# A change to a kernel

A Trainium2 kernel in Tile for eight cores. Each change is traced through the code before it is run; then its result is given, and at the end why.

## The inputs

From the reference program:

~~~python
D_MODEL = 1024
BATCH = 1
SEQ = 512
DEPTH = 1
GRID_W = 64
CTX_LEN = 256
RET_HEADS = 4
RET_QK_DIM = 256
RET_V_DIM = 512
RET_CHUNK = 128
CONV_DIM = D_MODEL
CONV_WIDTH = 31
D_FF = 2816
ROPE_BASE = 10000.0
EPS = 1e-6
N_MOD = 9
RET_QK_W = RET_HEADS * RET_QK_DIM
RET_V_W = RET_HEADS * RET_V_DIM
K0 = RET_QK_W
V0 = 2 * RET_QK_W
G0 = V0 + RET_V_W
C0 = G0 + RET_V_W
GA0 = C0 + 2 * CONV_DIM
GB0 = GA0 + D_MODEL
IN_WIDTH = GB0 + D_MODEL
IN_SPLITS = (K0, V0, G0, C0, GA0, GB0)
kernel_name = 'hybrid_retention_conformer_dit'
F32 = jnp.float32
_first_inputs = setup_float32
_narrow_inputs = setup_float32
~~~

The reference program's inputs, by name, type and shape, before any split over the cores:

~~~text
x: bfloat16 [1, 512, 1024]
c: bfloat16 [1, 1024]
ctx: bfloat16 [1, 256, 1024]
c_ctx: bfloat16 [1024]
w_mod: bfloat16 [1, 1024, 9216]
b_mod: bfloat16 [1, 9216]
norm_ffn1: bfloat16 [1, 1024]
w_ffn1_in: bfloat16 [1, 1024, 5632]
w_ffn1_out: bfloat16 [1, 2816, 1024]
norm_mix: bfloat16 [1, 1024]
w_in: bfloat16 [1, 1024, 10240]
ret_decay_f: bfloat16 [1, 4]
ret_decay_b: bfloat16 [1, 4]
ret_gn_w: bfloat16 [1, 2048]
w_ret_out: bfloat16 [1, 2048, 1024]
conv_w: bfloat16 [1, 31, 1024]
conv_b: bfloat16 [1, 1024]
conv_ln_w: bfloat16 [1, 1024]
conv_ln_b: bfloat16 [1, 1024]
w_conv_out: bfloat16 [1, 1024, 1024]
w_out: bfloat16 [1, 1024, 1024]
norm_ffn2: bfloat16 [1, 1024]
w_ffn2_in: bfloat16 [1, 1024, 5632]
w_ffn2_out: bfloat16 [1, 2816, 1024]
final_norm: bfloat16 [1024]
~~~

## The kernel

This version passes the check below.

~~~python
import numpy as np
from concourse import mybir
import concourse.bass as bass
BF = mybir.dt.bfloat16
F32 = mybir.dt.float32
ACT = mybir.ActivationFunctionType
OP = mybir.AluOpType
AX = mybir.AxisListType
EPS = 1e-6
G8 = [list(range(8))]
SZ = (128, 128, 96)
LNEXP = "natural_log_exp_and_others"
SILU = "silu_and_others"
CC, CA, CB = 0, 1, 2
def input_shard_spec():
    e = ("core_a", "core_b", "hbm")
    return {
        "c": (None, e), "c_ctx": (e,), "w_mod": (None, e, None), "ctx": (None, e, None),
        "conv_b": (None, e), "conv_ln_w": (None, e), "conv_ln_b": (None, e),
        "ret_gn_w": (None, e), "conv_w": (None, None, e),
        "w_ffn1_out": (None, e, None), "w_ffn2_out": (None, e, None), "w_out": (None, e, None),
        "w_ret_out": (None, None, e), "w_conv_out": (None, None, e),
    }
def kernel(tc, ins, outs):
    nc = tc.nc
    out = outs[0]
    ds = bass.ds
    import ml_dtypes
    bf = ml_dtypes.bfloat16
    inv = 10000.0 ** (-np.arange(0, 128, 2, dtype=np.float64) / 128.0)
    p64 = np.arange(128) % 64
    sgn = np.where(np.arange(128) < 64, -1.0, 1.0)[:, None]
    ar = np.arange(8)[None, :] * inv[p64][:, None]
    ac = np.arange(64)[None, :] * inv[p64][:, None]
    rope = np.concatenate([np.cos(ar), np.cos(ac), sgn * np.sin(ar), sgn * np.sin(ac)], axis=1).astype(np.float32)
    rope_d = nc.inline_tensor(rope, name="rope_tab")
    cst = np.zeros((128, 192), np.float32)
    cst[:, 0:128] = np.eye(128)
    for j in range(2):
        for p in range(128):
            cst[p, 128 + j * 32 + j * 16 + p % 16] = 1.0
    cst_d = nc.inline_tensor(cst.astype(bf), name="cst_tab")
    sel = np.zeros((8, 8, 128), np.float32)
    for r in range(8):
        hh = r // 2
        sel[r, 2 * hh: 2 * hh + 2, :] = 1.0 / 512
    sel_d = nc.inline_tensor(sel.astype(bf), name="sel_tab")
    import contextlib
    st = contextlib.ExitStack()
    with st:
        wp = st.enter_context(tc.sbuf_pool(name="w", bufs=1))
        ap = st.enter_context(tc.sbuf_pool(name="a", bufs=1))
        tp_ = st.enter_context(tc.sbuf_pool(name="tmp", bufs=1))
        pp = st.enter_context(tc.psum_pool(name="ps", bufs=8))
        class TP:
            def tile(self, shape, dt, name, bufs=None):
                if bufs is not None:
                    return tp_.tile(shape, dt, name=name, bufs=bufs)
                if shape[-1] <= 32 and len(shape) == 2:
                    return tp_.tile(shape, dt, name=name, tag="tt", bufs=6)
                if dt == F32:
                    return tp_.tile(shape, dt, name=name, tag="tf", bufs=8)
                return tp_.tile(shape, dt, name=name, tag="tb", bufs=8)
        tp = TP()
        def psum():
            return pp.tile([128, 512], F32, name="ps")
        def psum_bf():
            return pp.tile([128, 1024], BF, name="psb", tag="ps")
        U1 = ap.tile([128, 3, 8, 8, 32], BF, name="U1")
        RX1 = ap.tile([128, 3, 8, 256], BF, name="RX1")
        U2 = ap.tile([128, 3, 8, 8, 32], BF, name="U2")
        WM = ap.tile([128, 8192], BF, name="WM")
        SM = ap.tile([128, 6144], BF, name="SM")
        wm0 = ap.tile([128, 2048], BF, name="wm0")
        MG0 = ap.tile([128, 8, 32], F32, name="MG0")
        MG1 = ap.tile([128, 8, 112], F32, name="MG1")
        wk = wp.tile([128, 8, 256], BF, name="wk")
        wv = wp.tile([128, 8, 256], BF, name="wv")
        def view(t, o, n, f32=False):
            a = t[:]
            if len(a.shape) == 5:
                a = a.rearrange("p a b c d -> p (a b c d)")
            elif len(a.shape) == 4:
                a = a.rearrange("p a b c -> p (a b c)")
            elif len(a.shape) == 3:
                a = a.rearrange("p a b -> p (a b)")
            a = a[:, o:o + n]
            return a.bitcast(F32) if f32 else a
        wm1 = WM[:, 0:7168]
        dtmp = view(WM, 0, 6144, True)
        OG = view(WM, 0, 8192).rearrange("p (r j f) -> p r j f", r=8, j=2)
        YC = view(U1, 0, 4096).rearrange("p (r f) -> p r f", r=8)
        SG = view(U1, 4096, 2048)[0:8].rearrange("p (a f) -> p a f", a=4)
        SL = view(RX1, 0, 2048)[0:8].rearrange("p (a f) -> p a f", a=4)
        RXw = view(RX1, 2048, 4096).rearrange("p (c r f) -> p c r f", c=2, r=8)
        U3 = U2[:, 0:2]
        FO = view(WM, 0, 8192)[0:64].rearrange("p (r d) -> p r d", r=8)
        xc = view(SM, 0, 1024)[0:32]
        xab = view(SM, 1024, 1024)[0:64]
        xn = view(SM, 4352, 1536, True).rearrange("p (c k i) -> p c k i", c=3, k=8)
        m1 = view(SM, 5888, 224, True).rearrange("p (a b) -> p a b", b=2)
        P = view(SM, 0, 3072).rearrange("p (k f) -> p k f", k=6)
        oT = view(SM, 3072, 1024).rearrange("p (j f) -> p j f", j=2)
        rgs = view(SM, 4096, 1024).rearrange("p (j f) -> p j f", j=2)
        yv = view(SM, 5120, 1024, True)
        st.enter_context(tc.manual_schedule())
        ccol = wp.tile([128, 2], BF, name="ccol")
        cstt = wp.tile([128, 192], BF, name="cstt")
        ident = cstt[:, 0:128]
        for i in range(2):
            nc.sync.dma_start(out=wm0[:, i * 1024:(i + 1) * 1024], in_=ins["w_mod"][0, :, i * 1024:(i + 1) * 1024])
        nc.scalar.dma_start(out=ccol[:, 0:1], in_=ins["c"][0, :].rearrange("(a b) -> a b", b=1))
        nc.scalar.dma_start(out=ccol[:, 1:2], in_=ins["c_ctx"][:].rearrange("(a b) -> a b", b=1))
        nc.sync.dma_start(out=xc, in_=ins["ctx"][0])
        nc.scalar.dma_start(out=cstt[:], in_=cst_d[:])
        nc.scalar.preload_act_table_set(SILU)
        def r128(t):
            return t.rearrange("(a b) -> a b", b=128)
        bm = ins["b_mod"][0, :]
        rows0 = wp.tile([24, 128], BF, name="rows0")
        rows1 = wp.tile([108, 128], BF, name="rows1")
        nc.gpsimd.dma_start(out=rows0[0:16, :], in_=r128(bm[0:2048]))
        nc.gpsimd.dma_start(out=rows0[16:24, :], in_=r128(ins["norm_ffn1"][0, :]))
        dec = wp.tile([128, 2, 4], BF, name="dec")
        nc.gpsimd.dma_start(out=dec[:, 0, :], in_=ins["ret_decay_f"][0:1, :].to_broadcast([128, 4]))
        nc.gpsimd.dma_start(out=dec[:, 1, :], in_=ins["ret_decay_b"][0:1, :].to_broadcast([128, 4]))
        pid = nc.partition_id()
        hd = pid // 2
        bulk = []
        def big(eng, out_, in_, depth=2):
            i = eng.dma_start(out=out_, in_=in_)
            if len(bulk) >= depth:
                tc.add_manual_dep(i.ins, bulk[-depth].ins.name, mybir.DependencyInfo(mybir.DependencyClass.Sync, mybir.DependencyReason.DATA), reason="few loads in flight")
            bulk.append(i)
        for t in range(2):
            nc.sync.dma_start(out=xab[t * 32:(t + 1) * 32, :], in_=ins["x"][0, ds(pid * 32 + t * 256, 32), :])
        def load_in(nm):
            w = wp.tile([128, 8, 2, 352], BF, name=nm, tag="ffn_in")
            src = ins[nm][0].rearrange("(k p) f -> p k f", p=128)
            for m in range(2):
                for kh in range(2):
                    big(nc.sync, w[:, kh * 4:kh * 4 + 4, m, :], src[:, kh * 4:kh * 4 + 4, ds(pid * 352 + m * 2816, 352)])
            return w
        def load_out(nm):
            w = wp.tile([128, 3, 1024], BF, name=nm, tag="ffn_out")
            big(nc.sync, w[:, 0:2, :], ins[nm][0, 0:256, :].rearrange("(t p) d -> p t d", p=128))
            nc.sync.dma_start(out=w[0:96, 2, :], in_=ins[nm][0, 256:352, :])
            return w
        w1i = load_in("w_ffn1_in")
        cc_ctx = tc.collective(replica_groups=G8, sems=29, shared_outs=[MG0[:], MG1[:], U1[:], RX1[:], U2[:], WM[:], wk[:], wv[:]])
        cc = cc_ctx.__enter__()
        semi = [0]
        def bcast(dst, src, pat, **kw):
            s = cc.sems[semi[0]]
            semi[0] += 1
            cc.remote_dma_broadcast_einops(dst, src, remote_sem=s, **{("rearrange" if "S" in pat.split("->")[0] else "repeat"): pat}, **kw)
            cc.wait_inc(s, 16, acquire=[dst])
        AG = "R p f -> S p R f"
        w1o = load_out("w_ffn1_out")
        for i in range(4):
            big(nc.sync, wm1[:, i * 1792:(i + 1) * 1792], ins["w_mod"][0, :, 2048 + i * 1792:2048 + (i + 1) * 1792])
        win = ins["w_in"][0].rearrange("(k p) f -> p k f", p=128)
        def load_win(nm, off, n, w=None):
            w = w or wp.tile([128, 8, n], BF, name=nm)
            big(nc.sync, w[:], win[:, :, ds(off, n)])
            return w
        load_win("wk", hd * 256 + 1024, 256, wk)
        load_win("wv", pid * 256 + 2048, 256, wv)
        wq = load_win("wq", hd * 256, 256)
        wca = load_win("wca", pid * 128 + 6144, 128)
        wcg = load_win("wcg", pid * 128 + 7168, 128)
        wrg = load_win("wrg", pid * 256 + 4096, 256)
        wga = load_win("wga", pid * 128 + 8192, 128)
        wgb = load_win("wgb", pid * 128 + 9216, 128)
        wro = wp.tile([128, 16, 128], BF, name="wro")
        big(nc.sync, wro[:], ins["w_ret_out"][0].rearrange("(k p) f -> p k f", p=128))
        wco = wp.tile([128, 8, 128], BF, name="wco")
        big(nc.sync, wco[:], ins["w_conv_out"][0].rearrange("(k p) f -> p k f", p=128))
        wo = wp.tile([128, 1024], BF, name="wo")
        big(nc.sync, wo[:], ins["w_out"][0])
        epsb = wp.tile([128, 1], F32, name="epsb")
        nc.vector.memset(epsb[:], EPS)
        lnq = wp.tile([128, 1], F32, name="lnq")
        nc.vector.memset(lnq[:], float(np.log(1.0 / 16)))
        ones1 = wp.tile([128, 1], BF, name="ones1")
        nc.vector.memset(ones1[:], 1.0)
        onesm = wp.tile([128, 128], BF, name="onesm")
        nc.vector.memset(onesm[:], 1.0 / 1024)
        cf = wp.tile([128, 2], F32, name="cf")
        nc.scalar.activation(cf[:], ccol[:], ACT.Silu)
        nc.scalar.preload_act_table_set(LNEXP)
        cs = wp.tile([128, 4], BF, name="cs")
        nc.vector.tensor_copy(cs[:, 0:2], cf[:])
        nc.vector.tensor_sub(cs[:, 2:4], cf[:], cs[:, 0:2])
        pcol0 = psum_bf()
        nc.tensor.transpose(pcol0[:, 0:24], rows0[:], cstt[0:24, 0:24])
        col0 = wp.tile([128, 24], F32, name="col0")
        nc.vector.tensor_scalar(col0[:, 0:16], pcol0[:, 0:16], 0.125, None, op0=OP.mult)
        nc.vector.tensor_scalar(col0[:, 8:16], col0[:, 8:16], 0.125, None, op0=OP.add)
        nc.vector.tensor_copy(col0[:, 16:24], pcol0[:, 16:24])
        pm = psum()
        for b in range(16):
            nc.tensor.matmul(pm[:, 4 * b:4 * b + 4], wm0[:, b * 128:(b + 1) * 128], cs[:], start=True, stop=True)
        m0 = wp.tile([128, 16, 2], F32, name="m0")
        pmv = pm[:, 0:64].rearrange("p (b v) -> p b v", v=4)
        nc.vector.tensor_add(m0[:], pmv[:, :, 0:2], col0[:, 0:16].unsqueeze(2).to_broadcast([128, 16, 2]))
        nc.vector.tensor_add(m0[:], pmv[:, :, 2:4], m0[:])
        bcast(MG0[:], m0[:].rearrange("p a b -> p (a b)"), AG)
        h = ap.tile([128, 3, 8, 32], F32, name="h")
        def hc(c):
            return h[:, c]
        def flat(a):
            return a.rearrange("p k i -> p (k i)")
        px2 = psum_bf()
        for k in range(8):
            nc.tensor.transpose(px2[:, k * 64:(k + 1) * 64], xab[:, k * 128:(k + 1) * 128], cstt[0:64, 0:64])
        for c in (CA, CB):
            nc.vector.tensor_copy(hc(c), px2[:, 0:512].rearrange("p (k c i) -> p c k i", k=8, c=2)[:, c - 1])
        px = psum_bf()
        for k in range(8):
            nc.tensor.transpose(px[:, k * 32:(k + 1) * 32], xc[:, k * 128:(k + 1) * 128], cstt[0:32, 0:32])
        def square(c):
            sq = tp.tile([128, 256], BF, name="sq")
            nc.scalar.activation(sq[:], flat(hc(c)), ACT.Square)
            return sq
        def stat_mm(sq):
            p = psum()
            for k in range(8):
                nc.tensor.matmul(p[:, 0:32], onesm[:], sq[:, k * 32:(k + 1) * 32], start=(k == 0), stop=(k == 7))
            return p
        def rstd(p):
            rb = tp.tile([128, 32], F32, name="rb")
            nc.scalar.activation(rb[:], p[:, 0:32], ACT.Ln, bias=epsb[:])
            nc.scalar.activation(rb[:], rb[:], ACT.Exp, scale=-0.5)
            return rb
        def bk(a):
            return a.unsqueeze(2).to_broadcast([128, 8, 32])
        def bi(rb):
            return rb[:].unsqueeze(1).to_broadcast([128, 8, 32])
        def shift_send(t, sh, dst):
            ub = tp.tile([128, 8, 32], BF, name="ub")
            nc.vector.tensor_add(ub[:], t, bk(sh))
            bcast(dst.rearrange("p r k i -> p r (k i)"), flat(ub[:]), AG)
        rs = {c: rstd(stat_mm(square(c))) for c in (CA, CB)}
        nc.vector.tensor_mul(xn[:, CA], hc(CA), bi(rs[CA]))
        MS = wp.tile([128, 32], F32, name="MS")
        nc.vector.tensor_reduce(MS[:], MG0[:].rearrange("p r f -> p f r"), axis=AX.X, op=OP.add)
        MSv = MS[:].rearrange("p (m k v) -> p m k v", m=2, v=2)
        A1 = wp.tile([128, 2, 8], F32, name="A1")
        for c in (CA, CB, CC):
            v = 1 if c == CC else 0
            if c == CC:
                nc.vector.tensor_copy(flat(hc(CC)), px[:, 0:256])
                rC = rstd(stat_mm(square(CC)))
                nc.vector.tensor_mul(xn[:, CC], hc(CC), bi(rC))
            if c == CB:
                nc.vector.tensor_mul(xn[:, CB], hc(CB), bi(rs[CB]))
            else:
                nc.vector.tensor_mul(A1[:, v, :], MSv[:, 1, :, v], col0[:, 16:24])
            nc.vector.tensor_mul(xn[:, c], xn[:, c], bk(A1[:, v, :]))
            shift_send(xn[:, c], MSv[:, 0, :, v], U1[:, c])
        lg = wp.tile([128, 2], F32, name="lg")
        dsel = wp.tile([128, 2, 1], F32, name="dsel")
        nc.vector.tensor_copy(dsel[:], dec[:, :, ds(hd, 1)])
        dflat = dsel[:].rearrange("p a b -> p (a b)")
        dabs = wp.tile([128, 2], F32, name="dabs")
        lgn = wp.tile([128, 2], F32, name="lgn")
        b1 = wp.tile([128, 2], F32, name="b1")
        nc.scalar.activation(dabs[:], dflat, ACT.Abs)
        nc.scalar.activation(dabs[:], dabs[:], ACT.Exp, scale=-1.0)
        nc.scalar.activation(dabs[:], dabs[:], ACT.Ln, bias=1.0)
        nc.vector.scalar_tensor_tensor(lg[:], dflat, 0.0, dabs[:], op0=OP.min, op1=OP.subtract)
        nc.vector.tensor_scalar(lgn[:], lg[:], -1.0, None, op0=OP.mult)
        nc.vector.scalar_tensor_tensor(b1[:, 0:1], lg[:, 0:1], 512.0, lnq[:], op0=OP.mult, op1=OP.add)
        nc.vector.scalar_tensor_tensor(b1[:, 1:2], lg[:, 1:2], 256.0, lnq[:], op0=OP.mult, op1=OP.add)
        nc.scalar.preload_act_table_set(SILU)
        ROW = {}
        pos = [0]
        def addrow(nm, src, n):
            ROW[nm] = pos[0]
            nc.gpsimd.dma_start(out=rows1[pos[0]:pos[0] + n, :], in_=src)
            pos[0] += n
        addrow("bm1", r128(bm[2048:9216]), 56)
        addrow("nm", r128(ins["norm_mix"][0, :]), 8)
        addrow("n2", r128(ins["norm_ffn2"][0, :]), 8)
        addrow("cw", ins["conv_w"][0, :, :], 31)
        addrow("cb", r128(ins["conv_b"][0, :]), 1)
        addrow("lw", r128(ins["conv_ln_w"][0, :]), 1)
        addrow("lb", r128(ins["conv_ln_b"][0, :]), 1)
        addrow("gn", r128(ins["ret_gn_w"][0, :]), 2)
        rope_t = wp.tile([128, 144], F32, name="rope_t")
        nc.gpsimd.dma_start(out=rope_t[:], in_=rope_d[:])
        selg = wp.tile([8, 128], BF, name="selg")
        nc.gpsimd.dma_start(out=selg[:], in_=sel_d[ds(pid, 1)].rearrange("r a b -> (r a) b"))
        fnw = wp.tile([32, 1024], BF, name="fnw")
        nc.gpsimd.dma_start(out=fnw[:], in_=ins["final_norm"][:].unsqueeze(0).to_broadcast([32, 1024]))
        def ffn_in(U, wi, c, tiles=False, fill=None):
            hb = tp.tile([128, 3, 256], BF, name="hid", bufs=3)
            for t in range(3):
                sz = SZ[t]
                ps = psum()
                for m in range(2):
                    for k in range(8):
                        nc.tensor.matmul(ps[:sz, m * 256:(m + 1) * 256], wi[:, k, m, t * 128:t * 128 + sz], U[:, :, k, :], start=(k == 0), stop=(k == 7))
                sa = tp.tile([128, 256], F32, name="sa")
                nc.scalar.activation(sa[:sz], ps[:sz, 0:256], ACT.Silu)
                if tiles:
                    v3 = "p (r j q) -> p r j q"
                    nc.vector.tensor_mul(hb[:sz, t, :].rearrange("p (j r q) -> p r j q", j=2, r=8), ps[:sz, 256:512].rearrange(v3, r=8, j=2), sa[:sz].rearrange(v3, r=8, j=2))
                else:
                    nc.vector.tensor_mul(hb[:sz, t, :], ps[:sz, 256:512], sa[:sz])
                if fill:
                    fill[t]()
            return hb
        def evac_split(pb, ps, d0, i):
            src = ps[:].rearrange("p (k s i) -> p k s i", k=2, s=8)
            dst = pb[:].rearrange("p s k i -> p k s i")[:, d0:d0 + 2]
            if i % 2 == 0:
                nc.scalar.copy(dst, src)
            else:
                nc.vector.tensor_copy(dst, src)
        A2A = "R p S f -> S p R f"
        def send_parts(pb, RX):
            bcast(RX, pb[:].rearrange("p s k i -> p s (k i)"), A2A)
        def ffn_out(wo_, hb, RX):
            pb = tp.tile([128, 8, 8, 32], BF, name="pb", bufs=2)
            for i in range(4):
                ps = psum()
                for d in range(2):
                    for t in range(3):
                        nc.tensor.matmul(ps[:, d * 256:(d + 1) * 256], wo_[:SZ[t], t, (2 * i + d) * 128:(2 * i + d + 1) * 128], hb[:SZ[t], t, :], start=(t == 0), stop=(t == 2))
                evac_split(pb, ps, 2 * i, i)
            send_parts(pb, RX)
        def part_sum(RX):
            p = psum()
            for r in range(8):
                nc.tensor.matmul(p[:, 0:256], ident, RX[:, r, :], start=(r == 0), stop=(r == 7))
            return p[:, 0:256].rearrange("p (k i) -> p k i", k=8)
        def resid(c, p, g):
            t = tp.tile([128, 8, 32], F32, name="rs")
            nc.vector.tensor_mul(t[:], p, bk(g))
            nc.vector.tensor_add(hc(c), hc(c), t[:])
        hbA = ffn_in(U1[:, CA], w1i, CA)
        hbB = ffn_in(U1[:, CB], w1i, CB)
        pcol = psum_bf()
        nc.tensor.transpose(pcol[:, 0:108], rows1[:], cstt[0:108, 0:108])
        col = wp.tile([128, 108], F32, name="col")
        nc.vector.tensor_copy(col[:], pcol[:, 0:108])
        nc.vector.tensor_scalar(col[:, 0:56], col[:, 0:56], 0.125, None, op0=OP.mult)
        for o in (16, 40):
            nc.vector.tensor_scalar(col[:, o:o + 8], col[:, o:o + 8], 0.125, None, op0=OP.add)
        def C(nm, i=0, n=1):
            return col[:, ROW[nm] + i:ROW[nm] + i + n]
        pm2 = psum()
        for b in range(56):
            nc.tensor.matmul(pm2[:, 4 * b:4 * b + 4], wm1[:, b * 128:(b + 1) * 128], cs[:], start=True, stop=True)
        pmv2 = pm2[:, 0:224].rearrange("p (b v) -> p b v", v=4)
        nc.vector.tensor_add(m1, pmv2[:, :, 0:2], col[:, 0:56].unsqueeze(2).to_broadcast([128, 56, 2]))
        nc.vector.tensor_add(m1, pmv2[:, :, 2:4], m1)
        bcast(MG1[:], m1.rearrange("p a b -> p (a b)"), AG)
        ffn_out(w1o, hbA, RX1[:, CA])
        MY = wp.tile([128, 56, 2], F32, name="MY")
        G1h = wp.tile([128, 2, 8], F32, name="G1h")
        A2 = wp.tile([128, 2, 8], F32, name="A2")
        SH2 = wp.tile([128, 2, 8], F32, name="SH2")
        A3 = wp.tile([128, 8], F32, name="A3")
        G3h = wp.tile([128, 8], F32, name="G3h")
        def mod_vectors():
            nc.vector.tensor_reduce(MY[:].rearrange("p i b -> p (i b)"), MG1[:].rearrange("p r f -> p f r"), axis=AX.X, op=OP.add)
            for v in range(2):
                nc.vector.tensor_scalar(G1h[:, v, :], MY[:, 0:8, v], 0.5, None, op0=OP.mult)
                nc.vector.tensor_copy(SH2[:, v, :], MY[:, 8:16, v])
                nc.vector.tensor_mul(A2[:, v, :], MY[:, 16:24, v], C("nm", 0, 8))
            nc.vector.tensor_mul(A3[:], MY[:, 40:48, 0], C("n2", 0, 8))
            nc.vector.tensor_scalar(G3h[:], MY[:, 48:56, 0], 0.5, None, op0=OP.mult)
        def sum_resid(c, RX, g):
            resid(c, part_sum(RX), g)
            return square(c)
        def norm_send(c, sq, A, sh, dst):
            p = stat_mm(sq)
            t = tp.tile([128, 8, 32], F32, name="ha")
            nc.vector.tensor_mul(t[:], hc(c), bk(A))
            nc.vector.tensor_mul(t[:], t[:], bi(rstd(p)))
            shift_send(t[:], sh, dst)
        def sr1(c):
            return sum_resid(c, RX1[:, c], G1h[:, 1 if c == CC else 0, :])
        def ns1(c, sq):
            v = 1 if c == CC else 0
            norm_send(c, sq, A2[:, v, :], SH2[:, v, :], U2[:, c])
        it, t1, e1, e2 = dtmp[:, 0:896], dtmp[:, 896:1792], dtmp[:, 1792:2432], dtmp[:, 2432:3072]
        nc.gpsimd.iota(it, [[1, 896]], base=-384, channel_multiplier=-1, allow_small_or_imprecise_dtypes=True)
        DS = wp.tile([128, 896], F32, name="DS")
        DC = wp.tile([128, 640], F32, name="DC")
        G3B = ap.tile([128, 1024], F32, name="G3B")
        def g3_rows():
            gh = wp.tile([128, 8], BF, name="gh")
            gl = wp.tile([128, 8], F32, name="gl")
            nc.vector.tensor_copy(gh[:], G3h[:])
            nc.vector.tensor_sub(gl[:], G3h[:], gh[:])
            ones_b = wp.tile([128, 128], BF, name="ones_b")
            nc.vector.memset(ones_b[:], 1.0)
            ghf = wp.tile([128, 8], F32, name="ghf")
            nc.vector.tensor_copy(ghf[:], gh[:])
            for hf in range(2):
                dg = tp.tile([128, 2, 4, 128], BF, name="dg", bufs=2)
                for k in range(4):
                    nc.vector.tensor_scalar(dg[:, 0, k, :], ident, ghf[:, hf * 4 + k:hf * 4 + k + 1], None, op0=OP.mult)
                    nc.vector.tensor_scalar(dg[:, 1, k, :], ident, gl[:, hf * 4 + k:hf * 4 + k + 1], None, op0=OP.mult)
                keep["dg%d" % hf] = dg
            keep["ob"] = ones_b
        def g3_mm():
            for hf in range(2):
                p = psum()
                for a in range(2):
                    nc.tensor.matmul(p[:], keep["ob"][:], keep["dg%d" % hf][:, a].rearrange("p k f -> p (k f)"), start=(a == 0), stop=(a == 1))
                nc.scalar.copy(G3B[:, hf * 512:(hf + 1) * 512], p[:])
        cdiag = wp.tile([128, 31, 128], BF, name="cdiag")
        def diag(a, b):
            for j in range(a, b):
                nc.vector.tensor_scalar(cdiag[:, j, :], ident, C("cw", j), None, op0=OP.mult)
        keep = {}
        def fill_c0():
            diag(0, 12)
            mod_vectors()
        def fill_c1():
            keep["A"] = sr1(CA)
        def fill_c2():
            nc.scalar.preload_act_table_set(LNEXP)
            ns1(CA, keep["A"])
        hbC = ffn_in(U1[:, CC], w1i, CC, fill=[fill_c0, fill_c1, fill_c2])
        ffn_out(w1o, hbB, RX1[:, CB])
        diag(12, 31)
        ffn_out(w1o, hbC, RX1[:, CC])
        kT = ap.tile([128, 2, 768], BF, name="kT")
        qT = ap.tile([128, 2, 512], BF, name="qT")
        V = ap.tile([128, 6, 256], BF, name="V")
        yp = ap.tile([128, 544], BF, name="yp")
        nc.vector.memset(yp[:, 0:15], 0.0)
        nc.vector.memset(yp[:, 527:544], 0.0)
        def proj(w, j, c, p=None):
            if p is None:
                p = psum()[:, 0:256]
            for k in range(8):
                nc.tensor.matmul(p, w[:, k, j * 128:(j + 1) * 128], U2[:, c, :, k, :], start=(k == 0), stop=(k == 7))
            return p
        def tokens(c):
            uc = tp.tile([128, 8, 256], BF, name="uc", bufs=1)
            nc.vector.tensor_copy(uc[:].rearrange("p k (r i) -> p r k i", r=8), U2[:, c])
            return uc
        def vproj(c, j, uc):
            p = psum()
            for k in range(8):
                nc.tensor.matmul(p[:, 0:256], uc[:, k, j * 128:(j + 1) * 128], wv[:, k, :], start=(k == 0), stop=(k == 7))
            t = 4 + j if c == CC else 2 * (c - 1) + j
            nc.scalar.copy(V[:, t, :], p[:, 0:256])
        def rope_evac(p, dst, part, c0):
            cos = rope_t[:, 0:8] if part == 0 else rope_t[:, 8:72]
            sin = rope_t[:, 72:80] if part == 0 else rope_t[:, 80:144]
            if part == 0:
                cos, sin = cos[:, c0 // 64:c0 // 64 + 4], sin[:, c0 // 64:c0 // 64 + 4]
            sw = tp.tile([128, 256], F32, name="sw")
            nc.scalar.copy(sw[0:64, :], p[64:128, :])
            nc.scalar.copy(sw[64:128, :], p[0:64, :])
            ta = tp.tile([128, 256], F32, name="ta")
            def v3(a):
                return a.rearrange("p (r c) -> p r c", c=64)
            def bc(tab):
                if part == 0:
                    return tab.unsqueeze(2).to_broadcast([128, 4, 64])
                return tab.unsqueeze(1).to_broadcast([128, 4, 64])
            nc.vector.tensor_mul(v3(ta[:]), v3(p), bc(cos))
            nc.gpsimd.tensor_mul(v3(sw[:]), v3(sw[:]), bc(sin))
            return ta, sw, dst
        def rope_add(r):
            nc.vector.tensor_add(r[2], r[0][:], r[1][:])
        def sigm(dst, src):
            nc.scalar.activation(dst, src, ACT.Tanh, scale=0.5)
            nc.vector.tensor_scalar(dst, dst, 0.5, 0.5, op0=OP.mult, op1=OP.add)
        def c0_(c):
            return (c - 1) * 256
        def cv_proj(c):
            p = psum()
            pa_ = proj(wca, 0, c, p[:, 0:256])
            pg_ = proj(wcg, 0, c, p[:, 256:512])
            return p
        def cv_evac(c, p):
            sg = tp.tile([128, 256], F32, name="sg")
            sigm(sg[:], p[:, 256:512])
            nc.vector.tensor_mul(yp[:, 15 + c0_(c):271 + c0_(c)], p[:, 0:256], sg[:])
        def rproj(w, d, j, c):
            return rope_evac(proj(w, j, c), d[:, j, c0_(c):c0_(c) + 256], j, c0_(c))
        ucA = tokens(CA)
        r1 = rproj(wk, kT, 0, CA)
        sqB = sr1(CB)
        r2 = rproj(wk, kT, 1, CA)
        rope_add(r1)
        r1 = rproj(wq, qT, 0, CA)
        ns1(CB, sqB)
        rope_add(r2)
        r2 = rproj(wq, qT, 1, CA)
        rope_add(r1)
        vproj(CA, 0, ucA)
        sqC = sr1(CC)
        vproj(CA, 1, ucA)
        rope_add(r2)
        rgA = [proj(wrg, 0, CA)]
        ns1(CC, sqC)
        nc.vector.tensor_scalar(t1, it, lgn[:, 1:2], None, op0=OP.mult)
        nc.vector.scalar_tensor_tensor(t1, it, lg[:, 0:1], t1, op0=OP.mult, op1=OP.min)
        nc.scalar.activation(DS[:], t1, ACT.Exp, bias=lnq[:])
        nc.scalar.activation(e1, it[:, 0:640], ACT.Exp, bias=b1[:, 0:1], scale=lg[:, 0:1])
        nc.scalar.activation(e2, it[:, 0:640], ACT.Exp, bias=b1[:, 1:2], scale=lgn[:, 1:2])
        nc.scalar.preload_act_table_set(SILU)
        rgA.append(proj(wrg, 1, CA))
        pcA = cv_proj(CA)
        nc.gpsimd.tensor_add(DC[:], e1, e2)
        w2i = load_in("w_ffn2_in")
        w2o = load_out("w_ffn2_out")
        RX2 = [view(w_, 0, 2048).rearrange("p (j f) -> p j f", j=2) for w_ in (wk, wv)]
        gaS = ap.tile([128, 512], BF, name="gaS")
        gbS = ap.tile([128, 512], BF, name="gbS")
        def scores(c):
            c0 = c0_(c)
            for kt in range(6):
                p = psum()
                for j in range(2):
                    nc.tensor.matmul(p[:, 0:256], kT[:, j, kt * 128:(kt + 1) * 128], qT[:, j, c0:c0 + 256], start=(j == 0), stop=(j == 1))
                if kt < 4:
                    tab = DS[:, 384 - kt * 128 + c0:640 - kt * 128 + c0]
                else:
                    tab = DC[:, 128 - (kt - 4) * 128 + c0:384 - (kt - 4) * 128 + c0]
                nc.vector.tensor_mul(P[:, kt, c0:c0 + 256], p[:, 0:256], tab)
        def pv(c):
            c0 = c0_(c)
            sqs = []
            for j in range(2):
                p = psum()
                for kt in range(6):
                    nc.tensor.matmul(p[:, 0:256], V[:, kt, j * 128:(j + 1) * 128], P[:, kt, c0:c0 + 256], start=(kt == 0), stop=(kt == 5))
                nc.vector.tensor_copy(oT[:, j, c0:c0 + 256], p[:, 0:256])
                sq = tp.tile([128, 256], BF, name="sq")
                nc.scalar.activation(sq[:], p[:, 0:256], ACT.Square)
                sqs.append((oT[:, j, c0:c0 + 256], sq[:]))
            return sqs
        def conv(c):
            c0 = c0_(c)
            pc = psum()
            for j in range(31):
                nc.tensor.matmul(pc[:, 0:256], cdiag[:, j, :], yp[:, j + c0:j + c0 + 256], start=(j == 0), stop=(j == 30))
            nc.scalar.activation(yv[:, c0:c0 + 256], pc[:, 0:256], ACT.Identity, bias=C("cb"))
            yb16 = tp.tile([128, 256], BF, name="yb16")
            nc.vector.tensor_copy(yb16[:], yv[:, c0:c0 + 256])
            sq = tp.tile([128, 256], BF, name="sq")
            nc.scalar.activation(sq[:], yv[:, c0:c0 + 256], ACT.Square)
            return [(yb16[:], sq[:])]
        def stats(srcs, c, Sd):
            c0 = c0_(c)
            stt = tp.tile([1, 4, 256], BF, name="stt", bufs=2)
            p1 = psum()
            p2 = psum()
            nn = len(srcs)
            for i, (b16, sq) in enumerate(srcs):
                nc.tensor.matmul(p1[0:1, 0:256], ones1[:], b16, start=(i == 0), stop=(i == nn - 1))
                nc.tensor.matmul(p2[0:1, 0:256], ones1[:], sq, start=(i == 0), stop=(i == nn - 1))
            for a, p in ((0, p1), (2, p2)):
                nc.scalar.copy(stt[:, a, :], p[0:1, 0:256])
                nc.vector.tensor_sub(stt[:, a + 1, :], p[0:1, 0:256], stt[:, a, :])
            bcast(Sd[:, :, c0:c0 + 256], stt[:], "R p a f -> S (R p) a f")
        def mean_var(Sd, c, sl):
            c0 = c0_(c)
            p1 = psum()
            p2 = psum()
            for p, o in ((p1, 0), (p2, 2)):
                for a in range(2):
                    nc.tensor.matmul(p[:, 0:256], sl, Sd[:, o + a, c0:c0 + 256], start=(a == 0), stop=(a == 1))
            va = tp.tile([128, 256], F32, name="va")
            nc.scalar.activation(va[:], p1[:, 0:256], ACT.Square)
            nc.vector.tensor_sub(va[:], p2[:, 0:256], va[:])
            nc.vector.tensor_scalar(va[:], va[:], 0.0, EPS, op0=OP.max, op1=OP.add)
            nc.scalar.activation(va[:], va[:], ACT.Ln)
            nc.scalar.activation(va[:], va[:], ACT.Exp, scale=-0.5)
            return p1[:, 0:256], va[:]
        def rg_gate(c, ps=None):
            c0 = c0_(c)
            for j in range(2):
                p = ps[j] if ps else proj(wrg, j, c)
                rgf = tp.tile([128, 256], F32, name="rgf")
                nc.scalar.activation(rgf[:], p, ACT.Silu)
                nc.vector.tensor_scalar(rgs[:, j, c0:c0 + 256], rgf[:], C("gn", j), None, op0=OP.mult)
        def gab(c):
            c0 = c0_(c)
            sigm(gaS[:, c0:c0 + 256], proj(wga, 0, c))
            sigm(gbS[:, c0:c0 + 256], proj(wgb, 0, c))
        def gn_send(mv, c):
            c0 = c0_(c)
            mu, rs = mv
            ob = tp.tile([128, 2, 256], BF, name="ob", bufs=2)
            for j in range(2):
                on = tp.tile([128, 256], F32, name="on")
                nc.vector.tensor_sub(on[:], oT[:, j, c0:c0 + 256], mu)
                nc.vector.tensor_mul(on[:], on[:], rs)
                nc.vector.tensor_mul(ob[:, j, :], on[:], rgs[:, j, c0:c0 + 256])
            bcast(OG[:, :, :, c0:c0 + 256], ob[:], "R p j f -> S p R j f")
        def conv_norm(mv, c):
            c0 = c0_(c)
            mu, rs = mv
            yn = tp.tile([128, 256], F32, name="yn")
            nc.vector.tensor_sub(yn[:], yv[:, c0:c0 + 256], mu)
            nc.vector.tensor_mul(yn[:], yn[:], rs)
            return yn
        def conv_send(yn, c):
            c0 = c0_(c)
            yb = tp.tile([128, 256], BF, name="yb")
            nc.scalar.activation(yb[:], yn[:], ACT.Silu, scale=C("lw"), bias=C("lb"))
            bcast(YC[:, :, c0:c0 + 256], yb[:], AG)
        def hsplit(c, src):
            hi = tp.tile([128, 8, 32], BF, name="hhi", bufs=2)
            lo = tp.tile([128, 8, 32], BF, name="hlo", bufs=2)
            nc.vector.tensor_copy(hi[:], src)
            nc.vector.tensor_sub(lo[:], src, hi[:])
            return hi, lo
        def merge(c):
            c0 = c0_(c)
            py = psum()
            pyr, pyc = py[:, 0:256], py[:, 256:512]
            for k in range(8):
                nc.tensor.matmul(pyc, wco[:, k, :], YC[:, k, c0:c0 + 256], start=(k == 0), stop=(k == 7))
            mb = tp.tile([128, 256], F32, name="mb")
            nc.vector.tensor_mul(mb[:], pyc, gbS[:, c0:c0 + 256])
            i = 0
            for j in range(2):
                for r in range(8):
                    nc.tensor.matmul(pyr, wro[:, r * 2 + j, :], OG[:, r, j, c0:c0 + 256], start=(i == 0), stop=(i == 15))
                    i += 1
            ma = tp.tile([128, 256], F32, name="ma")
            nc.vector.tensor_mul(ma[:], pyr, gaS[:, c0:c0 + 256])
            mbf = tp.tile([128, 256], BF, name="mbf")
            nc.vector.tensor_add(mbf[:], ma[:], mb[:])
            pb = tp.tile([128, 8, 8, 32], BF, name="pb", bufs=2)
            for i in range(4):
                ps = psum()
                for d in range(2):
                    nc.tensor.matmul(ps[:, d * 256:(d + 1) * 256], wo[:, (2 * i + d) * 128:(2 * i + d + 1) * 128], mbf[:], start=True, stop=True)
                for d in range(2):
                    k = 2 * i + d
                    src = ps[:, d * 256:(d + 1) * 256].rearrange("p (s i) -> p s i", s=8)
                    if k % 2 == 0:
                        nc.scalar.mul(pb[:, :, k, :], src, MY[:, 24 + k, 0:1])
                    else:
                        nc.vector.tensor_scalar(pb[:, :, k, :], src, MY[:, 24 + k, 0:1], None, op0=OP.mult)
            send_parts(pb, RXw[:, c - 1])
        rg_gate(CA, rgA)
        cv_evac(CA, pcA)
        pcB = cv_proj(CB)
        cv_evac(CB, pcB)
        r1 = rproj(wk, kT, 0, CB)
        g3_rows()
        r2 = rproj(wk, kT, 1, CB)
        rope_add(r1)
        ucB = tokens(CB)
        r1 = rproj(wq, qT, 0, CB)
        rope_add(r2)
        r2 = rproj(wq, qT, 1, CB)
        rope_add(r1)
        vproj(CB, 0, ucB)
        vproj(CB, 1, ucB)
        rope_add(r2)
        def sum3(c, hl):
            p = psum()
            for a in range(2):
                nc.tensor.matmul(p[:, 0:256], ident, hl[a][:].rearrange("p k i -> p (k i)"), start=(a == 0), stop=False)
            for r in range(8):
                nc.tensor.matmul(p[:, 0:256], ident, RXw[:, c - 1, r, :], start=False, stop=(r == 7))
            return p
        def norm3(c, p):
            pv_ = p[:, 0:256].rearrange("p (k i) -> p k i", k=8)
            sq = tp.tile([128, 256], BF, name="sq")
            nc.scalar.activation(sq[:], p[:, 0:256], ACT.Square)
            pm_ = stat_mm(sq)
            t = tp.tile([128, 8, 32], F32, name="ha")
            nc.vector.tensor_mul(t[:], pv_, bk(A3[:]))
            nc.vector.tensor_mul(t[:], t[:], bi(rstd(pm_)))
            shift_send(t[:], MY[:, 32:40, 0], U3[:, c - 1])
        def ffn2_out(hb, c):
            for j in range(2):
                pt = tp.tile([128, 1024], BF, name="pt", bufs=2)
                for hf in range(2):
                    ps = psum()
                    for t in range(3):
                        nc.tensor.matmul(ps[:], hb[:SZ[t], t, j * 128:(j + 1) * 128], w2o[:SZ[t], t, hf * 512:(hf + 1) * 512], start=(t == 0), stop=(t == 2))
                    nc.vector.tensor_mul(pt[:, hf * 512:(hf + 1) * 512], ps[:], G3B[:, hf * 512:(hf + 1) * 512])
                bcast(RX2[c - 1][:, j, :], pt[:], "R (S q) f -> S (R q) f", sizes={"q": 16})
        def ystart(hl):
            ys = []
            for hf in range(2):
                y = psum()
                for k in range(4):
                    for a in range(2):
                        nc.tensor.matmul(y[0:32, k * 128:(k + 1) * 128], hl[a][:, hf * 4 + k, :], ident, start=(k == 0 and a == 0), stop=False, skip_group_check=True)
                ys.append(y)
            return ys
        def final(ys, c):
            for hf in range(2):
                for j in range(2):
                    nc.tensor.matmul(ys[hf][0:32, :], cstt[:, 128 + j * 32:160 + j * 32], RX2[c - 1][:, j, hf * 512:(hf + 1) * 512], start=False, stop=(j == 1), skip_group_check=True)
            s2 = tp.tile([32, 4], F32, name="s2")
            jk = tp.tile([32, 512], BF, name="jk", bufs=1)
            nc.scalar.activation(jk[:], ys[0][0:32, :], ACT.Square, accum_out=s2[:, 0:1])
            nc.scalar.activation(jk[:], ys[1][0:32, :], ACT.Square, accum_out=s2[:, 1:2])
            nc.vector.tensor_add(s2[:, 2:3], s2[:, 0:1], s2[:, 1:2])
            nc.scalar.activation(s2[:, 3:4], s2[:, 2:3], ACT.Ln, bias=epsb[0:32, :], scale=1.0 / 1024)
            nc.scalar.activation(s2[:, 3:4], s2[:, 3:4], ACT.Exp, scale=-0.5)
            yo = tp.tile([32, 1024], BF, name="yo", bufs=1)
            for hf in range(2):
                nc.vector.scalar_tensor_tensor(yo[:, hf * 512:(hf + 1) * 512], ys[hf][0:32, :], s2[:, 3:4], fnw[:, hf * 512:(hf + 1) * 512], op0=OP.mult, op1=OP.mult)
            p0 = (c - 1) * 32
            bcast(FO[p0:p0 + 32], yo[:], AG)
            nc.sync.dma_start(out=out[0].rearrange("(c r p) d -> c p r d", c=2, r=8)[c - 1], in_=FO[p0:p0 + 32])
        csA = conv(CA)
        ucC = tokens(CC)
        pk = [proj(wk, j, CC) for j in range(2)]
        g3_mm()
        stats(csA, CA, SL)
        for j in range(2):
            nc.scalar.copy(kT[:, j, 512:768], pk[j])
        vproj(CC, 0, ucC)
        vproj(CC, 1, ucC)
        hlA = hsplit(CA, hc(CA))
        hlB = hsplit(CB, hc(CB))
        scores(CA)
        pga = proj(wga, 0, CA)
        osA = pv(CA)
        sigm(gaS[:, 0:256], pga)
        pgb = proj(wgb, 0, CA)
        sigm(gbS[:, 0:256], pgb)
        stats(osA, CA, SG)
        nc.scalar.preload_act_table_set(LNEXP)
        scores(CB)
        ynA = conv_norm(mean_var(SL, CA, onesm[0:8, :]), CA)
        osB = pv(CB)
        mvA = mean_var(SG, CA, selg[:])
        gn_send(mvA, CA)
        nc.scalar.preload_act_table_set(SILU)
        conv_send(ynA, CA)
        stats(osB, CB, SG)
        rg_gate(CB)
        nc.scalar.preload_act_table_set(LNEXP)
        csB = conv(CB)
        mvB = mean_var(SG, CB, selg[:])
        gn_send(mvB, CB)
        stats(csB, CB, SL)
        merge(CA)
        pga = proj(wga, 0, CB)
        pgb = proj(wgb, 0, CB)
        ynB = conv_norm(mean_var(SL, CB, onesm[0:8, :]), CB)
        nc.scalar.preload_act_table_set(SILU)
        conv_send(ynB, CB)
        sigm(gaS[:, 256:512], pga)
        sigm(gbS[:, 256:512], pgb)
        nc.scalar.preload_act_table_set(LNEXP)
        merge(CB)
        p3 = sum3(CA, hlA)
        norm3(CA, p3)
        hlA = hsplit(CA, p3[:, 0:256].rearrange("p (k i) -> p k i", k=8))
        p3 = sum3(CB, hlB)
        norm3(CB, p3)
        hlB = hsplit(CB, p3[:, 0:256].rearrange("p (k i) -> p k i", k=8))
        nc.scalar.preload_act_table_set(SILU)
        h2A = ffn_in(U3[:, 0], w2i, CA, tiles=True)
        ffn2_out(h2A, CA)
        yA = ystart(hlA)
        def fill_1():
            nc.scalar.preload_act_table_set(LNEXP)
            final(yA, CA)
            nc.scalar.preload_act_table_set(SILU)
        def nothing():
            pass
        h2B = ffn_in(U3[:, 1], w2i, CB, tiles=True, fill=[nothing, fill_1, nothing])
        nc.scalar.preload_act_table_set(LNEXP)
        ffn2_out(h2B, CB)
        yB = ystart(hlB)
        final(yB, CB)
        cc_ctx.__exit__(None, None, None)
~~~

## The check

Each version is built for the chip and then run in the instruction-level simulator with its race detector on. The run must end, and the outputs must be finite and agree with the reference within bounds. A version can fail by a data race, a semaphore race, a deadlock, NaN or inf, wrong values, a read of memory that it has not written, or a refusal by the build. The simulator fills memory that was never written with NaN and refuses most reads of bytes that still belong to an earlier tile. Tile gives a tile its slot at its first write; tiles of one tag take their slots in the order in which the code first writes them, while other ready work may be reordered; a deadlock over slots is found when the kernel is built.

## Change 1, to the kernel above

~~~diff
--- before.py
+++ after.py
@@ -53,7 +53,9 @@
         tp_ = st.enter_context(tc.sbuf_pool(name="tmp", bufs=1))
         pp = st.enter_context(tc.psum_pool(name="ps", bufs=8))
         class TP:
-            def tile(self, shape, dt, name, bufs=None):
+            def tile(self, shape, dt, name, bufs=None, tag=None):
+                if tag is not None:
+                    return tp_.tile(shape, dt, name=name, tag=tag, bufs=bufs)
                 if bufs is not None:
                     return tp_.tile(shape, dt, name=name, bufs=bufs)
                 if shape[-1] <= 32 and len(shape) == 2:
@@ -323,7 +325,7 @@
         def send_parts(pb, RX):
             bcast(RX, pb[:].rearrange("p s k i -> p s (k i)"), A2A)
         def ffn_out(wo_, hb, RX):
-            pb = tp.tile([128, 8, 8, 32], BF, name="pb", bufs=2)
+            pb = tp.tile([128, 8, 8, 32], BF, name="pb", tag="pb", bufs=2)
             for i in range(4):
                 ps = psum()
                 for d in range(2):
@@ -402,7 +404,7 @@
             ghf = wp.tile([128, 8], F32, name="ghf")
             nc.vector.tensor_copy(ghf[:], gh[:])
             for hf in range(2):
-                dg = tp.tile([128, 2, 4, 128], BF, name="dg", bufs=2)
+                dg = tp.tile([128, 2, 4, 128], BF, name="dg", tag="pt", bufs=2)
                 for k in range(4):
                     nc.vector.tensor_scalar(dg[:, 0, k, :], ident, ghf[:, hf * 4 + k:hf * 4 + k + 1], None, op0=OP.mult)
                     nc.vector.tensor_scalar(dg[:, 1, k, :], ident, gl[:, hf * 4 + k:hf * 4 + k + 1], None, op0=OP.mult)
@@ -444,7 +446,7 @@
                 nc.tensor.matmul(p, w[:, k, j * 128:(j + 1) * 128], U2[:, c, :, k, :], start=(k == 0), stop=(k == 7))
             return p
         def tokens(c):
-            uc = tp.tile([128, 8, 256], BF, name="uc", bufs=1)
+            uc = tp.tile([128, 8, 256], BF, name="uc", tag="pb", bufs=2)
             nc.vector.tensor_copy(uc[:].rearrange("p k (r i) -> p r k i", r=8), U2[:, c])
             return uc
         def vproj(c, j, uc):
@@ -595,11 +597,10 @@
             c0 = c0_(c)
             mu, rs = mv
             ob = tp.tile([128, 2, 256], BF, name="ob", bufs=2)
-            for j in range(2):
-                on = tp.tile([128, 256], F32, name="on")
-                nc.vector.tensor_sub(on[:], oT[:, j, c0:c0 + 256], mu)
-                nc.vector.tensor_mul(on[:], on[:], rs)
-                nc.vector.tensor_mul(ob[:, j, :], on[:], rgs[:, j, c0:c0 + 256])
+            on = tp.tile([128, 2, 256], F32, name="on", bufs=1)
+            nc.vector.tensor_sub(on[:], oT[:, :, c0:c0 + 256], mu.unsqueeze(1).to_broadcast([128, 2, 256]))
+            nc.vector.tensor_mul(on[:], on[:], rs.unsqueeze(1).to_broadcast([128, 2, 256]))
+            nc.vector.tensor_mul(ob[:], on[:], rgs[:, :, c0:c0 + 256])
             bcast(OG[:, :, :, c0:c0 + 256], ob[:], "R p j f -> S p R j f")
         def conv_norm(mv, c):
             c0 = c0_(c)
@@ -619,24 +620,31 @@
             nc.vector.tensor_copy(hi[:], src)
             nc.vector.tensor_sub(lo[:], src, hi[:])
             return hi, lo
-        def merge(c):
-            c0 = c0_(c)
-            py = psum()
-            pyr, pyc = py[:, 0:256], py[:, 256:512]
+        def merge_c(c):
+            c0 = c0_(c)
+            p = psum()
             for k in range(8):
-                nc.tensor.matmul(pyc, wco[:, k, :], YC[:, k, c0:c0 + 256], start=(k == 0), stop=(k == 7))
-            mb = tp.tile([128, 256], F32, name="mb")
-            nc.vector.tensor_mul(mb[:], pyc, gbS[:, c0:c0 + 256])
+                nc.tensor.matmul(p[:, 0:256], wco[:, k, :], YC[:, k, c0:c0 + 256], start=(k == 0), stop=(k == 7))
+            return p
+        def merge_cg(c, p):
+            mb = tp.tile([128, 256], F32, name="mb", bufs=2)
+            nc.vector.tensor_mul(mb[:], p[:, 0:256], gbS[:, c0_(c):c0_(c) + 256])
+            return mb
+        def merge_r(c):
+            c0 = c0_(c)
+            p = psum()
             i = 0
             for j in range(2):
                 for r in range(8):
-                    nc.tensor.matmul(pyr, wro[:, r * 2 + j, :], OG[:, r, j, c0:c0 + 256], start=(i == 0), stop=(i == 15))
+                    nc.tensor.matmul(p[:, 0:256], wro[:, r * 2 + j, :], OG[:, r, j, c0:c0 + 256], start=(i == 0), stop=(i == 15))
                     i += 1
+            return p
+        def merge_w(c, p, mb):
             ma = tp.tile([128, 256], F32, name="ma")
-            nc.vector.tensor_mul(ma[:], pyr, gaS[:, c0:c0 + 256])
+            nc.vector.tensor_mul(ma[:], p[:, 0:256], gaS[:, c0_(c):c0_(c) + 256])
             mbf = tp.tile([128, 256], BF, name="mbf")
             nc.vector.tensor_add(mbf[:], ma[:], mb[:])
-            pb = tp.tile([128, 8, 8, 32], BF, name="pb", bufs=2)
+            pb = tp.tile([128, 8, 8, 32], BF, name="pb", tag="pb", bufs=2)
             for i in range(4):
                 ps = psum()
                 for d in range(2):
@@ -649,22 +657,6 @@
                     else:
                         nc.vector.tensor_scalar(pb[:, :, k, :], src, MY[:, 24 + k, 0:1], None, op0=OP.mult)
             send_parts(pb, RXw[:, c - 1])
-        rg_gate(CA, rgA)
-        cv_evac(CA, pcA)
-        pcB = cv_proj(CB)
-        cv_evac(CB, pcB)
-        r1 = rproj(wk, kT, 0, CB)
-        g3_rows()
-        r2 = rproj(wk, kT, 1, CB)
-        rope_add(r1)
-        ucB = tokens(CB)
-        r1 = rproj(wq, qT, 0, CB)
-        rope_add(r2)
-        r2 = rproj(wq, qT, 1, CB)
-        rope_add(r1)
-        vproj(CB, 0, ucB)
-        vproj(CB, 1, ucB)
-        rope_add(r2)
         def sum3(c, hl):
             p = psum()
             for a in range(2):
@@ -672,18 +664,18 @@
             for r in range(8):
                 nc.tensor.matmul(p[:, 0:256], ident, RXw[:, c - 1, r, :], start=False, stop=(r == 7))
             return p
-        def norm3(c, p):
-            pv_ = p[:, 0:256].rearrange("p (k i) -> p k i", k=8)
+        def norm3a(c, p):
             sq = tp.tile([128, 256], BF, name="sq")
             nc.scalar.activation(sq[:], p[:, 0:256], ACT.Square)
-            pm_ = stat_mm(sq)
-            t = tp.tile([128, 8, 32], F32, name="ha")
-            nc.vector.tensor_mul(t[:], pv_, bk(A3[:]))
+            t = tp.tile([128, 8, 32], F32, name="ha3", bufs=2)
+            nc.vector.tensor_mul(t[:], p[:, 0:256].rearrange("p (k i) -> p k i", k=8), bk(A3[:]))
+            return t, sq
+        def norm3b(c, t, pm_):
             nc.vector.tensor_mul(t[:], t[:], bi(rstd(pm_)))
             shift_send(t[:], MY[:, 32:40, 0], U3[:, c - 1])
         def ffn2_out(hb, c):
             for j in range(2):
-                pt = tp.tile([128, 1024], BF, name="pt", bufs=2)
+                pt = tp.tile([128, 1024], BF, name="pt", tag="pt", bufs=2)
                 for hf in range(2):
                     ps = psum()
                     for t in range(3):
@@ -716,40 +708,63 @@
             p0 = (c - 1) * 32
             bcast(FO[p0:p0 + 32], yo[:], AG)
             nc.sync.dma_start(out=out[0].rearrange("(c r p) d -> c p r d", c=2, r=8)[c - 1], in_=FO[p0:p0 + 32])
+        def p3v(p):
+            return p[:, 0:256].rearrange("p (k i) -> p k i", k=8)
+        rg_gate(CA, rgA)
+        cv_evac(CA, pcA)
+        pcB = cv_proj(CB)
+        cv_evac(CB, pcB)
+        nc.scalar.preload_act_table_set(LNEXP)
+        r1 = rproj(wk, kT, 0, CB)
+        r2 = rproj(wk, kT, 1, CB)
+        rope_add(r1)
+        ucB = tokens(CB)
         csA = conv(CA)
+        rope_add(r2)
+        vproj(CB, 0, ucB)
+        stats(csA, CA, SL)
+        vproj(CB, 1, ucB)
         ucC = tokens(CC)
+        g3_rows()
         pk = [proj(wk, j, CC) for j in range(2)]
-        g3_mm()
-        stats(csA, CA, SL)
         for j in range(2):
             nc.scalar.copy(kT[:, j, 512:768], pk[j])
-        vproj(CC, 0, ucC)
-        vproj(CC, 1, ucC)
         hlA = hsplit(CA, hc(CA))
         hlB = hsplit(CB, hc(CB))
+        vproj(CC, 0, ucC)
+        ynA = conv_norm(mean_var(SL, CA, onesm[0:8, :]), CA)
+        vproj(CC, 1, ucC)
+        nc.scalar.preload_act_table_set(SILU)
+        conv_send(ynA, CA)
         scores(CA)
         pga = proj(wga, 0, CA)
         osA = pv(CA)
         sigm(gaS[:, 0:256], pga)
         pgb = proj(wgb, 0, CA)
+        stats(osA, CA, SG)
         sigm(gbS[:, 0:256], pgb)
-        stats(osA, CA, SG)
         nc.scalar.preload_act_table_set(LNEXP)
-        scores(CB)
-        ynA = conv_norm(mean_var(SL, CA, onesm[0:8, :]), CA)
-        osB = pv(CB)
+        r1 = rproj(wq, qT, 0, CB)
+        r2 = rproj(wq, qT, 1, CB)
+        rope_add(r1)
+        rope_add(r2)
         mvA = mean_var(SG, CA, selg[:])
         gn_send(mvA, CA)
         nc.scalar.preload_act_table_set(SILU)
-        conv_send(ynA, CA)
+        scores(CB)
+        g3_mm()
+        pcm = merge_c(CA)
+        osB = pv(CB)
+        mbA = merge_cg(CA, pcm)
+        rg_gate(CB)
         stats(osB, CB, SG)
-        rg_gate(CB)
         nc.scalar.preload_act_table_set(LNEXP)
         csB = conv(CB)
         mvB = mean_var(SG, CB, selg[:])
         gn_send(mvB, CB)
+        prA = merge_r(CA)
+        merge_w(CA, prA, mbA)
         stats(csB, CB, SL)
-        merge(CA)
         pga = proj(wga, 0, CB)
         pgb = proj(wgb, 0, CB)
         ynB = conv_norm(mean_var(SL, CB, onesm[0:8, :]), CB)
@@ -758,13 +773,17 @@
         sigm(gaS[:, 256:512], pga)
         sigm(gbS[:, 256:512], pgb)
         nc.scalar.preload_act_table_set(LNEXP)
-        merge(CB)
         p3 = sum3(CA, hlA)
-        norm3(CA, p3)
-        hlA = hsplit(CA, p3[:, 0:256].rearrange("p (k i) -> p k i", k=8))
+        tA, sqA = norm3a(CA, p3)
+        hlA = hsplit(CA, p3v(p3))
+        prB = merge_r(CB)
+        norm3b(CA, tA, stat_mm(sqA))
+        pcm = merge_c(CB)
+        merge_w(CB, prB, merge_cg(CB, pcm))
         p3 = sum3(CB, hlB)
-        norm3(CB, p3)
-        hlB = hsplit(CB, p3[:, 0:256].rearrange("p (k i) -> p k i", k=8))
+        tB, sqB = norm3a(CB, p3)
+        norm3b(CB, tB, stat_mm(sqB))
+        hlB = hsplit(CB, p3v(p3))
         nc.scalar.preload_act_table_set(SILU)
         h2A = ffn_in(U3[:, 0], w2i, CA, tiles=True)
         ffn2_out(h2A, CA)
~~~

### Trace

1. Hunks in order.
- `TP.tile` gains `tag`.
- `ffn_out`'s `pb`, `tokens`' `uc` and the merge `pb` share tag "pb", two slots.
- `dg` and `pt` share tag "pt", two slots.
- `gn_send` works on [128,2,256] with `on` in its own single slot.
- `merge` is split into `merge_c`, `merge_cg`, `merge_r`, `merge_w`; `mb` gets its own two slots.
- `norm3` is split into `norm3a` and `norm3b`; `ha3` gets its own two slots.
- The CB projection block moves below `final`, and its order changes. `conv(CA)` and `stats(csA, CA, SL)` now precede `tokens(CC)` and `pk`. `conv_send(ynA, CA)` precedes `scores(CA)`. The wq projections of CB and `g3_mm` move later.
- The tail interleaves `sum3`, `merge_r` and `norm3b`.

2. Semaphores: `sems=29`. The `bcast` calls are MG0 1, U1 3, MG1 1, RX1 3, U2 3, stats 4, gn 2, conv 2, parts 2, U3 2, RX2 4, FO 2, which is 29. Each call takes a fresh `cc.sems[semi[0]]`, and all cores run the same order. No index is reused.

3. Tag "pb": both shapes are 4096 bytes. First writes run pbA s0, pbB s1, pbC s0, ucA s1, ucB s0, ucC s1, merge CA s0, merge CB s1. ucA's write needs pbB's send finished, and that send was issued in `ffn_out(w1o, hbB, ...)`. ucC needs `vproj(CA, 1, ucA)`, which is earlier. Merge CA needs `vproj(CB, 1, ucB)`, also earlier, and merge CB needs `vproj(CC, 1, ucC)`. No later instruction is awaited, so no cycle arises.

4. Tag "pt": dg0 and dg1 fill both slots (2048 bytes each) in `g3_rows`; `g3_mm` reads them after `scores(CB)`; the first `pt` comes in `ffn2_out`, much later. `G3B` is written by `g3_mm` before `ffn2_out` reads it. This closes.

5. Ring tags. On "tf", the r2 pair of `rproj(wk, kT, 1, CB)` lives across `conv(CA)`, which allocates only BF tiles, to `rope_add(r2)`. `ynA` is followed by its `conv_send` with no "tf" tile between. On "tb", csB's two tiles live across one `mbf`. `hhi` and `hlo`: the third pair needs the old hlA released, and `sum3(CA, hlA)` is earlier. PSUM: `pcm` with `pv`'s two accumulators, or `p3` with prB, the statistics and pcm, stay below eight. No ring is exhausted.

6. Are `gn_send`'s operands legal? `oT[:, :, c0:c0 + 256]` is SBUF, and `mu.unsqueeze(1).to_broadcast([128, 2, 256])` is the single PSUM input; the Trainium skill's PSUM page allows VectorE one tensor input from PSUM. The next two operations are all SBUF. Shapes agree at [128,2,256].

7. Local data before use. `scores(CA)` needs all of kT: CB by the two `rope_add` calls, CC by `nc.scalar.copy(kT[:, j, 512:768], pk[j])`, both earlier. `pv(CA)` needs V tiles 0 to 5, all written before it. `scores(CB)` follows the wq `rope_add` calls. `conv(CA)` reads yp up to column 285, and `cv_evac(CB, pcB)` is earlier. `merge_cg(CB, pcm)` follows the gbS sigmoid. Nothing unwritten is read.

8. Remote writes must also wait for the receiver's last reads of overlaid bytes. `YC` lies over U1[:, CC] and U1[:, CA]. A sender's `conv_send(ynA)` needs SL from every core; each core's SL matmuls follow `ffn_in(U1[:, CC], ...)` on TensorE, and the TensorE page states that matmuls complete in program order. The U1 reads are therefore over when YC arrives.

9. `OG` lies over WM, where `it`, `e1` and `e2` lived. A sender's `gn_send(CA)` needs SG from every core, SG needs `pv(CA)`, and its scores need DS and DC, made from those bytes. Ordered. `U3`, `RX2` and `FO` are sent after each receiver's partial sums or parts of a later stage, behind its reads of U2, wk, wv and OG. Ordered.

10. `SL = view(RX1, 0, 2048)[0:8]` lies over RX1[:, CC], partitions 0 to 7. The receiver's last read there is `sqC = sr1(CC)`, through `part_sum(RX1[:, CC])`. What orders another core's `bcast(Sd[:, :, c0:c0 + 256], ...)` of SL for CA after that read?

11. Before the change, `pk = [proj(wk, j, CC) ...]` stood ahead of `stats(csA, CA, SL)` on TensorE. `pk` reads U2[:, CC], which needs every core's `ns1(CC, sqC)`, and that needs every core's `sr1(CC)`. The sender's SL data was thereby behind every receiver's read.

12. After the change the sender's order is `conv(CA)`, `rope_add(r2)`, `vproj(CB, 0, ucB)`, `stats(csA, CA, SL)`, `vproj(CB, 1, ucB)`, `tokens(CC)`, `pk`. What do the SL statistics now depend on? `conv(CA)` needs yp of CA and CB, thus U2 CA and U2 CB from all cores. The receiver sends U2 CB in `ns1(CB, sqB)`, ahead of its `sr1(CC)`. The sender's own `sr1(CC)` needs the receiver's RX1 CC parts, which shows that the receiver sent them, not that it summed its own copy. ACT and VectorE of the sender likewise touch no U2 CC before the statistics: the ucB copy reads CB, and slot s0 waits only for the pbC send.

13. Concrete case: receiver Q has sent U2 CB and its pbC, and still has `rproj(wq, qT, 1, CA)` and `vproj(CA, 0, ucA)` ahead of `sr1(CC)`. Core R has all U2 CB, runs its CB projections and `conv(CA)`, and broadcasts SL into Q's RX1[:, CC]. Q's identity matmuls over those bytes have no edge to that write. A slow third core's RX1 CC parts to Q could even land after SL. Usual timing favours Q, since R has two cv projections, two key projections and 31 conv matmuls first, but timing is not order.

14. Could `cc.wait_inc(s, 16, acquire=[dst])` restore an order? If that wait sat on the same in-order queue that issues the sends, the wait for U2 CC would precede the SL send. The printed lines do not show which engine takes it; `acquire=[dst]` only states an order for users of `dst`. R's local dependency tracking covers R's own read, not Q's.

15. Weighing: slots, semaphores, operands and local order close. The remaining place is the SL broadcast over RX1[:, CC], which lost its path through U2 CC when `stats` moved ahead of `pk`. The forecast is a data race between the remote write of SL and another core's `part_sum` of RX1[:, CC]; the unseen placement of the waits is the main doubt.

Verdict before the run: it fails with a data race (chance of passing: 36 in 100).

### Result

The version failed with a data race.

~~~text
concourse.bass_interp.WorkerRaceCondition: Worker process crashed during simulation: 1 (exit code 1), 2 (exit code 1), 3 (exit code 1), 4 (exit code 1), 5 (exit code 1), 6 (exit code 1), 8 (exit code 1)
Worker 1 raised bass_rust.RaceCondition: Multi-core race on RX1_107: prior op issued by core 0, current op issued by core 2 (detected on core 0)
WRITE(RX1_107) without proper synchronization with prior op READ(RX1_107) which is core 0 PE instruction #806, but this WRITE is only synchronized with core 0 PE instructions through #772.
Prior Instruction I-891 :  PE Matmult wait:S[DMAHOSTGEN1_88]>=48 out=[dt.float32@ps_890_set:[[512, 128], [1, 256]]] in=[dt.bfloat16@RX1_107_set:[[6144, 128], [1, 256]], dt.bfloat16@cstt_119_set:[[192, 128], [1, 128]]] start_tensor_calc=True stop_tensor_calc=False tile_size=(128, 128) tile_position=(0, 0) ldweights=False  layer=timed_kernel
Current Instruction I-1108 :  PL RemoteDMABroadcastHostgenTriggerAnt wait:S[DVE_88]>=134 out=[dt.bfloat16@RX1_107_set:[[6144, 8], [512, 4], [1, 256]]] in=[dt.bfloat16@stt_1099_set:[[1024, 1], [1, 1024]]] contiguous_bytes=512 remote_sem=112 remote_sem_name=collective_11_88 local_sem_update=SyncUpdate(sync_type='semaphore', id=145, ant_name='DMAHOSTGEN0_88', update_mode='sem-add-imm', update_value=16, update_reg=None) src_stride_d=0 src_stride_i=512 src_stride_j=0 dst_stride_s=262144 dst_stride_i=1024 dst_stride_j=0 dim_i=4 dim_j=1 dst_shared=False cce=0 cce_dtype=0 replica_group_size=8 port_pee [cut]
Prior Instruction Traceback:
File "kernel.py", line 505, in kernel
sqC = sr1(CC)
File "kernel.py", line 388, in sr1
return sum_resid(c, RX1[:, c], G1h[:, 1 if c == CC else 0, :])
File "kernel.py", line 379, in sum_resid
resid(c, part_sum(RX), g)
File "kernel.py", line 339, in part_sum
nc.tensor.matmul(p[:, 0:256], ident, RX[:, r, :], start=(r == 0), stop=(r == 7))
Current Instructi
~~~

## Trying a fix

Steps 11 and 12 found it: core 0's PE instruction #806 (I-891, `sqC = sr1(CC)`) reads `RX1_107`; core 2's broadcast I-1108 from `stt_1099` is ordered only through #772. The repair puts `stats(csA, CA, SL)` behind `pk` again, keeping the other moves.

~~~diff
--- before.py
+++ after.py
@@ -723,9 +723,9 @@
         rope_add(r2)
         vproj(CB, 0, ucB)
-        stats(csA, CA, SL)
         vproj(CB, 1, ucB)
         ucC = tokens(CC)
         g3_rows()
         pk = [proj(wk, j, CC) for j in range(2)]
+        stats(csA, CA, SL)
         for j in range(2):
             nc.scalar.copy(kT[:, j, 512:768], pk[j])
~~~

The SL matmuls now follow `pk` on TensorE, so each SL send depends on U2 CC from every core and hence on every `sr1(CC)`. `mean_var(SL, CA, ...)` still comes later. The two `pk` accumulators plus two statistics tiles fit in eight PSUM slots, and no "tb" tile is allocated while `csA` waits. Semaphores stay at 29. The remaining risk is another overlay race in the reordered tail, which the first fault could have hidden. Chance of passing: 88 in 100.

The patched version passed the check.

The run confirms that `stats(csA, CA, SL)` behind `pk` removes the reported race, and the check reported no other fault; the patched version was not run on a chip. The patch cures the fault by a real dependency. It gives up the SL send ahead of `pk`, which now also stands behind `vproj(CB, 1, ucB)`, `tokens(CC)` and `g3_rows()`. Behind the first of the two `pk` projections alone it would also be ordered.

## Why change 1 failed

The deciding rule, from the code and the message, is that a remote write over a receiver's buffer needs a path from that receiver's last read. A declared `cc.wait_inc` by default executes nothing and holds no engine; this core's later reads and writes of the buffers in `acquire=` wait for its count. The declared wait for U2 CC therefore did not hold the SL send, as nothing that led to the send touched U2 CC. Before the change, `pk` read U2 CC and so waited for that count, and the TensorE order of `pk` ahead of the statistics supplied the path.

On a chip no printed evidence shows the write landing before the read, so on this evidence only the checker objects.

The trace in hindsight. The forecast was right, and by the right cause; steps 10 to 12 decided it.

Step 1 says that `conv(CA)` now precedes `tokens(CC)` and `pk`. It already did before the change; only `stats(csA, CA, SL)` moved ahead of them.

Step 14 rested on the unseen placement of the waits; it is settled that `cc.wait_inc` by default executes nothing and holds no engine, so its doubt falls away. Step 13's late parts from a third core were not shown by a run. The trace named no second fault, and the patched version showed none.

To carry over. When a change moves a remote broadcast earlier and its destination overlays an older buffer, recheck that the broadcast is still ordered after every receiver's last read of the overlaid bytes, for example through data that each receiver sends after that read. Here the lost dependency was a projection of another chunk that had merely stood ahead on TensorE.
